# Adaptive-norm transformer layers with attention, MLP, convolution and forget-gate attention

A Trainium2 kernel in raw Bass, and a series of changes to it. Each change is traced through the code, then its result is given.

The kernel keeps the residual stream in `x_t` as eight tiles `X[k]` of 128 rows by 512 tokens, and runs one layer after another over it. Each weight product is three float32r matmuls (`mm3`) over high and low halves of both operands, accumulated in one of eight PSUM banks and, in the `gemm` functions, read out by an `evac` function. Every instruction is recorded by `Engine.put` with the tickets (semaphore, count) it must wait for; buffers and banks carry the tickets of their last readers in `.rel`, and `barrier()` gathers the last tickets of the four compute engines and the stores before memory is reused. Conditioning columns in `mods` come from `ada` jobs, which load rows into `ada_raws` and reduce them on the Vector engine, paced by `ada_rate` at each `take`. `Norm` gathers squares in `acc` and, for layer norms, sums in `dsum`, with `shift` first subtracting a per-token value from all eight tiles.

## The inputs

The reference program's inputs, by name, type and shape:

~~~text
x: float32 [1, 512, 1024]
c: float32 [1, 1024]
ada_w: float32 [1, 1024, 6144]
ada_b: float32 [1, 6144]
norm1_g: float32 [1, 1024]
norm2_g: float32 [1, 1024]
w_in: float32 [1, 1024, 4352]
attn_sinks: float32 [1, 8]
rel_bias: float32 [32, 16]
w_branch_a: float32 [1, 512, 1024]
w_branch_b: float32 [1, 512, 1024]
w_out: float32 [1, 1024, 1024]
w_mlp_in: float32 [1, 1024, 4096]
w_mlp_out: float32 [1, 4096, 1024]
final_g: float32 [1024]
c_2: float32 [1, 1024]
w_ada_2: float32 [2, 1024, 6144]
b_ada_2: float32 [2, 6144]
conv_w_in_2: float32 [1, 1024, 3072]
conv_w_2: float32 [1, 3, 1024]
conv_w_out_2: float32 [1, 1024, 1024]
w_ada_kv_2: float32 [1024, 2048]
b_ada_kv_2: float32 [2048]
w_k_2: float32 [1024, 1024]
w_v_2: float32 [1024, 1024]
w_f_2: float32 [1024, 16]
b_f_2: float32 [16]
attn_w_q_2: float32 [1, 1024, 1024]
attn_w_o_2: float32 [1, 1024, 1024]
ffn_w_gate_2: float32 [2, 1024, 2816]
ffn_w_up_2: float32 [2, 1024, 2816]
ffn_w_down_2: float32 [2, 2816, 1024]
ln1_g_2: float32 [2, 1024]
ln1_b_2: float32 [2, 1024]
ln2_g_2: float32 [2, 1024]
ln2_b_2: float32 [2, 1024]
~~~

## The kernel

This version passes the check below. Parts that the changes do not touch are left out, as marked.

~~~python
import math
from contextlib import ExitStack
import numpy as np
import concourse.bass as bass
from concourse import mybir
F = mybir.dt.float32
R = mybir.dt.float32r
ALU = mybir.AluOpType
ACT = mybir.ActivationFunctionType
P = 128
T = 512
D = 1024
KT = D // P
NEG = -1.0e30
LOW = -3.0e38
RMS_EPS = 1e-6
LN_EPS = 1e-5
ALPHA = math.sqrt(2.0)
QSCALE = 0.125
NW = 2
NRAW = 2
FF1 = 4096
FF2 = 2816
VECS = [("ada_b", 48), ("norm1_g", 8), ("norm2_g", 8), ("final_g", 8), ("b_ada_2", 96), ("b_ada_kv_2", 16),
        ("ln1_g_2", 16), ("ln1_b_2", 16), ("ln2_g_2", 16), ("ln2_b_2", 16), ("conv_w_2", 24)]
VCOL = {}
# ... lines 27 to 30 left out
NV = _n
C_ID, C_ONE, C_MASK, C_HEAD = 0, 128, 256, 768
NC = 784
SKEW = P * 648
# ... lines 35 to 52 left out
class Bind:
    def matmul(self, *a, **k):
        return lambda e: e.matmul(*a, **k)
    def transpose(self, *a, **k):
        return lambda e: e.transpose(*a, **k)
    def activation(self, *a, **k):
        return lambda e: e.activation(*a, **k)
    def tensor_tensor(self, *a, **k):
        return lambda e: e.tensor_tensor(*a, **k)
    def tensor_scalar(self, *a, **k):
        return lambda e: e.tensor_scalar(*a, **k)
    def tensor_copy(self, *a, **k):
        return lambda e: e.tensor_copy(*a, **k)
    def scalar_tensor_tensor(self, *a, **k):
        return lambda e: e.scalar_tensor_tensor(*a, **k)
    def tensor_tensor_reduce(self, *a, **k):
        return lambda e: e.tensor_tensor_reduce(*a, **k)
    def tensor_tensor_scan(self, *a, **k):
        return lambda e: e.tensor_tensor_scan(*a, **k)
    def reciprocal(self, *a, **k):
        return lambda e: e.reciprocal(*a, **k)
    def memset(self, *a, **k):
        return lambda e: e.memset(*a, **k)
    def dma(self, sem, *a, **k):
        return lambda e: e.dma_start(*a, **k).then_inc(sem, 16)
BIND = Bind()
class Engine:
    def __init__(self, sem, serial=False):
        self.sem, self.count, self.ops, self.seen, self.serial = sem, 0, [], {}, serial
    def put(self, waits, fn, inc=True):
        need = {}
        stack = [waits, self.last() if self.serial and self.count else None]
        while stack:
            w = stack.pop()
            if isinstance(w, list):
                stack.extend(w)
            elif w is not None:
                sem, value = w
                if value > self.seen.get(id(sem), 0):
                    self.seen[id(sem)] = value
                    need[id(sem)] = sem
        self.ops.append(([(s, self.seen[k]) for k, s in need.items()], fn(BIND), inc))
        if inc:
            self.count += 1
        return (self.sem, self.count)
    def last(self):
        return (self.sem, self.count)
    def replay(self, eng):
        for waits, fn, inc in self.ops:
            for sem, value in waits:
                eng.wait_ge(sem, value)
            ins = fn(eng)
            if inc:
                ins.then_inc(self.sem, 1)
class Buf:
    def __init__(self, ap, rel=None):
        self.ap, self.rel = ap, list(rel or [])
class Ring:
    def __init__(self, bufs):
        self.bufs, self.n = bufs, 0
    def next(self):
        self.n += 1
        return self.bufs[(self.n - 1) % len(self.bufs)]
class DmaSem:
    def __init__(self, sem):
        self.sem, self.count = sem, 0
def build(nc, a, out_t, scratch):
    ctx = ExitStack()
    with ctx:
        names = [0]
        def sb(stack, shape, dt):
            names[0] += 1
            return stack.enter_context(nc.sbuf_tensor(f"t{names[0]}", [P] + shape, dt))
        def semaphore(name):
            return ctx.enter_context(nc.semaphore(name))
        pe, act, dve, pool, sp = (Engine(semaphore(f"s_{n}"), n == "pool") for n in ("pe", "act", "dve", "pool", "sp"))
        ndma = [0]
        def dsem():
            ndma[0] += 1
            return DmaSem(semaphore(f"d{ndma[0]}"))
        stores = []
        def dma(ds, waits, dst, src):
            ds.count += 16
            s = ds.sem
            sp.put(waits, lambda e: e.dma(s, dst, src), inc=False)
            return (s, ds.count)
        def pool_dma(ds, waits, dst, src):
            ds.count += 16
            s = ds.sem
            pool.put(waits, lambda e: e.dma(s, dst, src), inc=False)
            return (s, ds.count)
        def barrier():
            return [e.last() for e in (pe, act, dve, pool)] + list(stores)
        psum = [Buf(ctx.enter_context(nc.psum_tensor(f"ps{i}", [P, T], F))) for i in range(8)]
        x_t = sb(ctx, [KT, T], F)
        raw = sb(ctx, [NRAW, 2048], F)
        WH = sb(ctx, [NW, 2048], R)
        WL = sb(ctx, [NW, 2048], R)
# ... lines 151 to 164 left out
        X = [Buf(x_t[:, k, :]) for k in range(KT)]
# ... lines 166 to 175 left out
        def load_x(waits):
            for hf in range(2):
                k0 = 4 * hf
                xload[hf] = dma(dx[hf], waits, x_t[:, k0:k0 + 4, :],
                                a["x_t"][k0 * P:(k0 + 4) * P, :].rearrange("(kt p) n -> p kt n", p=P))
                for k in range(k0, k0 + 4):
# ... lines 182 to 185 left out
        def plan_A(w, r0, c0, n):
            plan.extend(("A", w, r0 + 512 * s, c0) for s in range(n))
        def plan_B(w, c0):
            plan.append(("B", w, 0, c0))
# ... lines 190 to 234 left out
            def __init__(self, ap, rel):
                self.ap, self.rel, self.sem, self.busy = ap, list(rel), dsem(), False
            def take(self):
                assert not self.busy
                self.busy = True
                return self
            def done(self, tickets):
                self.rel, self.busy = tickets, False
        raws = [Raw(raw[:, i, :], []) for i in range(NRAW)]
        ada_sems = [DmaSem(semaphore(f"ada{i}")) for i in range(6)]
# ... lines 245 to 248 left out
        SHAPE = {"A": (4, 512), "B": (8, 256), "C": (2, 1024)}
# ... lines 250 to 308 left out
        def take(kind, w, r0, c0):
            n = state["take"]
            assert plan[n] == (kind, w, r0, c0), (plan[n], kind, w, r0, c0)
            ready_for(n)
            ahead(n + 1)
            ada_credit[0] += ada_rate[0]
            ada_step(int(ada_credit[0]))
            ada_credit[0] %= 1
            ada_load()
            state["take"] += 1
            s = Slot()
            kt, nn = SHAPE[kind]
            b = n % NW
            s.hi = WH[:, b, :].rearrange("p (kt n) -> p kt n", kt=kt)
            s.lo = WL[:, b, :].rearrange("p (kt n) -> p kt n", kt=kt)
            s.ready = w_conv.pop(n)
            s.b = b
            return s
        def release(s, ticket):
            w_rel[s.b] = [ticket]
        ada = []
        ada_pending = []
        cs_ready = [None]
        cs_last = [None]
        mod_raw = {}
        def ada_jobs(name, row0, nrows, col0, which):
            for r in range(0, nrows, 256):
                ada.append((name, row0 + r, col0 + r // P, which))
        def silu_c(landed):
            r = ada_raws[-1].take()
            t = act.put([landed, r.rel], lambda e: e.activation(r.ap[:, 0:D], csb[:, :], ACT.Sigmoid))
            t = dve.put([t], lambda e: e.tensor_tensor(csb[:, :], csb[:, :], r.ap[:, 0:D], ALU.mult))
            r.done([t])
            cs_ready[0] = t
        cs_now = [0]
        ada_hold = [False]
        ada_queue = [dma]
        def ada_memory(stack, n, rel):
            assert not ada_pending
            ada_hold[0] = False
            ada_raws[:] = [Raw(sb(stack, [2048], F)[:, :], rel) for _ in range(n)]
            for r, sem in zip(ada_raws, ada_sems[:3] if ada_queue[0] is dma else ada_sems[3:]):
                r.sem = sem
        def ada_end():
            ada_step()
            ada_raws[:] = []
        def ada_load():
            while ada and not ada_hold[0]:
                free = [r for r in ada_raws if not r.busy]
                if not free:
                    return
                if ada[0][3] != cs_now[0]:
                    if ada_pending:
                        return
                    silu_c(dma(d_cs, [cs_last[0]], csb[:, :], a["c_b2"]))
                    cs_now[0] = ada[0][3]
                name, row, col, _ = ada.pop(0)
                r = free[0].take()
                src = a[name][row:row + 256, :].rearrange("(a p) k -> p a k", p=P)
                ada_pending.append((r, ada_queue[0](r.sem, r.rel, r.ap.rearrange("p (a k) -> p a k", a=2), src), col))
        def ada_step(most=100):
            while ada_pending and most:
                most -= 1
                r, landed, col = ada_pending.pop(0)
                t = None
                for i in range(2):
                    v = r.ap[:, i * D:(i + 1) * D]
                    t = dve.put([landed, cs_ready[0]], lambda e: e.tensor_tensor_reduce(
                        out=v, in0=v, in1=csb[:, :], scale=1.0, scalar=0.0, op0=ALU.mult, op1=ALU.add,
                        accum_out=mods[:, col + i:col + i + 1]))
                r.done([t])
                cs_last[0] = t
                mod_raw[col] = t
        def ada_until(col_end, col0):
            need = range(col0, col_end, 2)
            while not all(c in mod_raw for c in need):
                assert ada_pending or not ada_hold[0]
                ada_load()
                ada_step(1)
            return [mod_raw[c] for c in need]
        def mod_bias(col0, n, vcol):
            w = ada_until(col0 + n, col0)
            return dve.put([w, t_vec], lambda e: e.tensor_tensor(
                mods[:, col0:col0 + n], mods[:, col0:col0 + n], vec[:, vcol:vcol + n], ALU.add))
        def mcol(v, k):
            return mods[:, v * 8 + k:v * 8 + k + 1]
        def vcol(name, k):
            return vec[:, VCOL[name] + k:VCOL[name] + k + 1]
        def mm3(bank, w_hi, w_lo, h_hi, h_lo, first, last, waits, inc):
            pe.put(waits, lambda e: e.matmul(bank, w_hi, h_hi, start=first, stop=False), inc=False)
            pe.put([], lambda e: e.matmul(bank, w_hi, h_lo, start=False, stop=False), inc=False)
            return pe.put([], lambda e: e.matmul(bank, w_lo, h_hi, start=False, stop=last), inc=inc)
        def gemm_A(w, r0, c0, nslots, rhs, bset, evac, last="i", mid=None):
            banks = [psum[4 * bset + i] for i in range(4)]
            done = [None] * 4
            def tile(sl, i, kt, first, final, waits):
                hi, lo, tk = rhs(kt)
                c = slice(i * P, (i + 1) * P)
                return mm3(banks[i].ap[:, :], sl.hi[:, kt % 4, c], sl.lo[:, kt % 4, c], hi, lo, first, final,
                           [sl.ready, tk, waits], final or (kt % 4 == 3 and i == 3))
            for s in range(nslots):
                sl = take("A", w, r0 + 512 * s, c0)
                final = s == nslots - 1
                ks = range(4 * s, 4 * s + 4)
                if final and last == "i":
                    for i in range(4):
                        for kt in ks:
                            done[i] = tile(sl, i, kt, kt == 0, kt == ks[3], banks[i].rel if kt == 0 else None)
                        if i == 3:
                            release(sl, done[3])
                        if i == 1 and mid:
                            mid()
                        evac(i, banks[i], done[i])
                else:
                    for kt in ks:
                        for i in range(4):
                            done[i] = tile(sl, i, kt, kt == 0, final and kt == ks[3], banks[i].rel if kt == 0 else None)
                    release(sl, done[3])
                    if final:
                        for i in range(4):
                            evac(i, banks[i], done[i])
        def gemm_B(w, c0, rhs, ring, evac):
            sl = take("B", w, 0, c0)
            for i in range(2):
# ... lines 433 to 441 left out
                evac(i, bank, t)
        def gemm_V(w, c0, lhs, ring, evac):
            sl = take("B", w, 0, c0)
            for pair in range(2):
                bank = ring.next()
                for hf in range(2):
                    tok = slice((2 * pair + hf) * P, (2 * pair + hf + 1) * P)
                    o = bank.ap[:, 256 * hf:256 * hf + 256]
                    for kt in range(8):
                        hi, lo, tk = lhs(kt)
                        t = mm3(o, hi[:, tok], lo[:, tok], sl.hi[:, kt, :], sl.lo[:, kt, :], kt == 0, kt == 7,
                                [sl.ready, tk, bank.rel if kt == 0 and hf == 0 else None], kt == 7)
                        if kt % 2:
                            yield
                if pair == 1:
                    release(sl, t)
                evac(pair, bank, t)
        def run(gen):
            for _ in gen or ():
                pass
        def chain(*gens):
            for g in gens:
                yield from g
        def split(src, hi_ap, lo_ap, waits, hi_waits):
            hi = act.put([waits, hi_waits], lambda e: e.activation(hi_ap, src, ACT.Copy))
            lo = dve.put([waits, hi, hi_waits], lambda e: e.tensor_tensor(lo_ap, src, hi_ap.bitcast(F), ALU.subtract))
            return [hi, lo]
        col4 = cols[:, 56:64]
        col_rel = []
        class Norm:
            def __init__(self, stack, rel, layer, adder=dve):
                self.adder = adder
                self.ahead = adder is dve
                m = [Buf(sb(stack, [T], F)[:, :], rel) for _ in range(6)] if stack is not None else rel
                self.acc, self.rs, self.sq = m[0], m[1], Ring(m[2:4])
                self.tm = Ring(m[4:6])
                self.layer = layer
                if layer:
                    self.s, self.dsum = m[4], m[5]
                self.t = self.td = self.late = None
            spare = 7
            def shift(self):
                t = pe.put([xt[0], psum[self.spare].rel, t_cst], lambda e: e.matmul(
                    psum[self.spare].ap[:, :], ones, X[0].ap, start=True, stop=True))
                t = act.put([t, self.s.rel], lambda e: e.activation(self.s.ap, psum[self.spare].ap[:, :], ACT.Copy, scale=8.0))
                psum[self.spare].rel = [t]
                for k in range(KT):
                    xt[k] = [dve.put([t, xt[k]], lambda e: e.tensor_tensor(X[k].ap, X[k].ap, self.s.ap, ALU.subtract))]
                self.sums(0)
            def add(self, k):
                if k or not self.layer:
                    self.sums(k)
            def sums(self, k):
                if self.layer:
                    if self.td is None:
                        self.td = pool.put([xt[k], self.dsum.rel], lambda e: e.tensor_copy(self.dsum.ap, X[k].ap))
                    else:
                        self.td = pool.put([xt[k], self.td], lambda e: e.tensor_tensor(
                            self.dsum.ap, self.dsum.ap, X[k].ap, ALU.add))
                if self.t is None:
                    self.t = act.put([xt[k], self.acc.rel], lambda e: e.activation(self.acc.ap, X[k].ap, ACT.Square))
                    return
                b = self.sq.next()
                t = act.put([xt[k], b.rel], lambda e: e.activation(b.ap, X[k].ap, ACT.Square))
                self.flush()
                def late():
                    self.t = self.adder.put([t, self.t], lambda e: e.tensor_tensor(self.acc.ap, self.acc.ap, b.ap, ALU.add))
                    b.rel = [self.t]
                self.late = late
# ... lines 511 to 514 left out
            def finish(self, eps):
                self.flush()
                if self.ahead:
                    ahead(state["take"] + 1)
                q, d, r = psum[3], psum[7], psum[5]
                dg = self.rs
                blocks = [slice(i * P, (i + 1) * P) for i in range(4)]
                w = [self.t, self.td, q.rel, t_cst]
                for i, c in enumerate(blocks):
                    t = pe.put(w, lambda e: e.matmul(q.ap[:, i:i + 1], self.acc.ap[:, c], ones[:, 0:1], start=True, stop=True))
                if self.layer:
                    for i, c in enumerate(blocks):
# ... lines 527 to 549 left out
        def halves(t):
            return (t[:, 0, :, :], t[:, 1, :, :])
        HH = halves(H_t)
        Ht = [[] for _ in range(KT)]
        Hrel = [[]]
        def rhs_H(k):
            return HH[0][:, k, :], HH[1][:, k, :], Ht[k]
        cA, cB, cC, cD, cE, cF = (cols[:, 8 + 8 * i:16 + 8 * i] for i in range(6))
        def modulated(nm, k, src, waits, A, B, cw, dst, rel):
            b = nm.sq.next()
            t = act.put([waits, cw, b.rel], lambda e: e.activation(
# ... lines 561 to 567 left out
        def mod8(v):
            return mods[:, 8 * v:8 * v + 8]
        def vec8(name, l=0):
            return vec[:, VCOL[name] + 8 * l:VCOL[name] + 8 * l + 8]
        def fold(A, B, w, v_shift, v_scale, g, b):
            t = dve.put([w, t_vec], lambda e: e.scalar_tensor_tensor(
                out=A, in0=mod8(v_scale), scalar=1.0, in1=g, op0=ALU.add, op1=ALU.mult))
            if b is None:
                return [t, dve.put([w], lambda e: e.tensor_copy(B, mod8(v_shift)))]
            t2 = dve.put([w, t_vec], lambda e: e.scalar_tensor_tensor(
                out=B, in0=mod8(v_scale), scalar=1.0, in1=b, op0=ALU.add, op1=ALU.mult))
            return [t, dve.put([t2], lambda e: e.tensor_tensor(B, B, mod8(v_shift), ALU.add))]
# ... lines 580 to 592 left out
        def renorm(nm, eps, hs, xA, xB, xw, x_eng=None):
# ... lines 594 to 620 left out
            if late:
                late[0](late[1])
        def scaled(dst, src, f):
            return dve.put([t_vec], lambda e: e.tensor_scalar(dst, src, f, None, ALU.mult))
        def residual(k, bank, tk, gate, w, nm=None):
            xt[k] = [dve.put([tk, xt[k], w], lambda e: e.scalar_tensor_tensor(
                out=X[k].ap, in0=bank.ap[:, :], scalar=gate, in1=X[k].ap, op0=ALU.mult, op1=ALU.add))]
            bank.rel = xt[k]
            if nm is not None:
                nm.add(k)
# ... lines 631 to 634 left out
        OFF = {"causal": [0, 128, 384, 768], "swa": [0, 128, 384, 640]}
        class Head:
            pass
        def scores(h, ab):
# ... lines 639 to 645 left out
            for i in range(4):
                k0 = 0 if h.kind == "causal" else max(0, i - 1) * P
                n = (i + 1) * P - k0
                N = max(256, n)
# ... lines 650 to 754 left out
        SEQ = {"causal": ["v0", "t2", "v1", "t3", "+t0", "v2", "+t1", "v3"],
               "swa": ["v0", "v1", "+t0", "v2", "v3", "+t1"]}
        LEAD = {"causal": [8, 8, 8, 9, 10, 11, 12, 12], "swa": [10, 11, 12, 12, 12, 13]}
        NORM = {"causal": 1, "swa": 0}
# ... lines 759 to 854 left out
        KV = [Buf(sb(ph, [6144], R), rel1) for _ in range(2)]
        pt_t = sb(ph, [2, 1280], R)
        def k_view(b):
            return b.ap[:, 0:4096].rearrange("p (s h n) -> p s h n", s=2, h=4)
        def v_view(b):
            return b.ap[:, 4096:6144].rearrange("p (s t n) -> p s t n", s=2, t=4)
        def zero_halves(b, rel):
            tks = []
            kv = k_view(b)
            for s in range(2):
                for odd in range(2):
                    r = slice(0, 64) if odd else slice(64, 128)
                    v = kv[r, s, odd::2, :].bitcast(F)
                    tks.append(pool.put(rel, lambda e, v=v: e.memset(v, 0.0)))
            return tks
        def attn_bufs(rel, pt):
            ab = AttnBufs()
            xf = x_t[:, :, :].rearrange("p k n -> p (k n)")
            ab.sp = Ring([Buf(xf[:, 0:1280], rel), Buf(xf[:, 1280:2560], rel)])
            ab.bias = Ring([Buf(xf[:, 2560:3072], rel), Buf(xf[:, 3072:3584], rel)])
            ab.stats = Ring([Buf(stat[:, 0, :, :], rel), Buf(stat[:, 1, :, :], rel)])
            ab.pt = (pt[:, 0, :], pt[:, 1, :])
            ab.pt_rel = [list(rel) for _ in range(4)]
            return ab
# ... lines 879 to 900 left out
        def evac_v(b, ready):
            def f(pair, bank, tk):
                vv = v_view(b)
                src = bank.ap[:, :].rearrange("p (t n) -> p t n", t=2)
                ready[pair] = split(src, vv[:, 0, 2 * pair:2 * pair + 2, :], vv[:, 1, 2 * pair:2 * pair + 2, :], [tk], b.rel)
                bank.rel = ready[pair]
            return f
        def group_heads(kv, zero, q, q_ready, k_ready, v_ready, t0, make):
            kk, vv = k_view(kv), v_view(kv)
            hs = []
            for n in range(4):
                h = Head()
                h.kind, h.sink, h.extra, h.pt_ready, h.after = "causal", None, None, {}, lambda: None
                p = t0 + n // 2
                h.q = (q[:, 0, p, :], q[:, 1, p, :])
                h.q_ready = lambda p=p: q_ready[p]
                h.k = (kk[:, 0, n, :], kk[:, 1, n, :])
                h.k_ready = lambda n=n: [k_ready[n], zero]
                c = slice((n // 2) * P, (n // 2 + 1) * P)
                h.v = (lambda j, c=c: vv[:, 0, j, c], lambda j, c=c: vv[:, 1, j, c])
                h.v_ready = lambda: [v_ready[0], v_ready[1]]
                h.r0 = 64 * (n % 2)
                h.o = h.q
                make(h, n)
                hs.append(h)
            return hs
# ... lines 927 to 980 left out
        def free_kv(kv, h):
            def after():
                kv.rel = [h.done]
            h.after = after
# ... lines 985 to 987 left out
        def release_bias(h):
            h.bias_buf.rel = [h.bias_done]
# ... lines 990 to 1010 left out
            def make(h, n, g=g):
                h.start = bias_loader(h, 8 + 4 * g + n, 512)
# ... lines 1013 to 1027 left out
        MG = sb(ph, [2, KT, T], R)
# ... lines 1029 to 1039 left out
        def rhs_of(t, ready):
            return lambda k: (t[:, 0, k, :], t[:, 1, k, :], ready[k])
        for hf in range(2):
            sgs, ms = [None] * 4, [None] * 4
            def evac_sig(i, bank, tk):
                b = sg_r.next()
                t = act.put([tk, b.rel], lambda e: e.activation(b.ap, bank.ap[:, :], ACT.Sigmoid))
                bank.rel = [t]
                sgs[i] = (b, t)
            def evac_ya(i, bank, tk):
                b, t = sgs[i]
                m = m_r.next()
                t = dve.put([tk, t, m.rel], lambda e: e.tensor_tensor(m.ap, bank.ap[:, :], b.ap, ALU.mult))
                bank.rel = [t]
                b.rel = [t]
                ms[i] = (m, t)
            def evac_yb(i, bank, tk):
                b, t = sgs[i]
                y = y_r.next()
                m, tm_ = ms[i]
                t = dve.put([tk, t, y.rel], lambda e: e.tensor_tensor(y.ap, bank.ap[:, :], b.ap, ALU.mult))
# ... lines 1061 to 1064 left out
                k = 4 * hf + i
                MGt[k] = split(m.ap, MG[:, 0, k, :], MG[:, 1, k, :], [t], rel2)
                m.rel = MGt[k]
            if hf:
                gemm_A("w_in", 0, 2304 + 512 * hf, 2, rhs_H, 0, evac_sig)
            else:
                for i, (b, t) in enumerate(first_gate):
                    sgs[i] = (b, act.put([t], lambda e: e.activation(b.ap, b.ap, ACT.Sigmoid)))
            gemm_A("w_branch_a", 0, 512 * hf, 1, rhs_of(Qa, oa_ready), 1, evac_ya)
            gemm_A("w_in", 0, 3328 + 512 * hf, 2, rhs_H, 0, evac_sig)
            gemm_A("w_branch_b", 0, 512 * hf, 1, rhs_of(Qb, ob_ready), 1, evac_yb)
        Hrel[0] = [pe.last()]
        t_g1 = mod_bias(16, 8, VCOL["ada_b"] + 16)
        nm = Norm(None, sg_r.bufs + y_r.bufs, False)
        for hf in range(2):
            ada_hold[0] = True
            if hf:
                t_mod = mod_bias(24, 16, VCOL["ada_b"] + 24)
                w2 = fold(cA, cB, t_mod, 3, 4, vec8("norm2_g"), None)
            gemm_A("w_out", 0, 512 * hf, 2, rhs_of(MG, MGt), hf, lambda i, bank, tk, hf=hf: residual(
                4 * hf + i, bank, tk, mcol(2, 4 * hf + i), t_g1, nm), "k" if hf == 0 else "i")
        rms_h(nm, [w2], cA, cB)
        ada_end()
        rel3 = barrier()
        ph.close()
        outer.close()
        ph = ExitStack()
        ada_memory(ph, 3, rel3)
        nm = Norm(ph, rel3, False)
        ada_rate[0] = 1.6
        AC = [sb(ph, [2, 4, T], R) for _ in range(2)]
        f_r = Ring([Buf(sb(ph, [T], F)[:, :], rel3) for _ in range(4)])
        ac_rel = [rel3, rel3]
        def mlp_in(f):
            act_t = AC[f % 2]
            ready = [None] * 4
            def evac(i, bank, tk):
                b = f_r.next()
                t = act.put([tk, b.rel], lambda e: e.activation(b.ap, bank.ap[:, :], ACT.Relu))
                bank.rel = [t]
                t = pool.put([t], lambda e: e.tensor_tensor(b.ap, b.ap, b.ap, ALU.mult))
                ready[i] = split(b.ap, act_t[:, 0, i, :], act_t[:, 1, i, :], [t], ac_rel[f % 2])
                b.rel = ready[i]
            gemm_A("w_mlp_in", 0, 512 * f, 2, rhs_H, 0, evac)
            return rhs_of(act_t, ready)
        def mods2(l, part, n):
            return mod_bias(48 + 48 * l + part, n, VCOL["b_ada_2"] + 48 * l + part)
        V0 = 6
        for f in range(FF1 // 512):
            r = mlp_in(f)
            end = f == FF1 // 512 - 1
            if f == 0:
                t_mod = mod_bias(40, 8, VCOL["ada_b"] + 40)
            if f == FF1 // 512 - 2:
                ada_hold[0] = True
            if end:
                t_m2 = mods2(0, 0, 48)
                wx = scaled(cC, vec8("final_g"), ALPHA)
                w2 = fold(cE, cF, t_m2, V0, V0 + 1, vec8("final_g"), None)
                wz = dve.put([], lambda e: e.memset(cD, 0.0))
            for hf in range(2):
                gemm_A("w_mlp_out", 512 * f, 512 * hf, 1, r, hf if end else 1 - hf, lambda i, bank, tk, hf=hf: residual(
                    4 * hf + i, bank, tk, mcol(5, 4 * hf + i), t_mod, nm if end else None), "i" if hf else "k")
            ac_rel[f % 2] = [pe.last()]
        Hrel[0] = [pe.last()]
        renorm(nm, rmse, [(cE, cF, w2, HH, Ht, Hrel[0])], cC, cD, [wx, wz])
        ada_end()
        rel4 = barrier()
        ph.close()
        ph = ExitStack()
        ada_memory(ph, 3, rel4)
        nm = Norm(ph, rel4, True)
        ada_rate[0] = 1.6
        YC = sb(ph, [2, KT, T], R)
        g_r = Ring([Buf(sb(ph, [T], F)[:, :], rel4) for _ in range(4)])
        u_r = Ring([Buf(sb(ph, [T + 2], F)[:, :], rel4) for _ in range(2)])
        c_r = Ring([Buf(sb(ph, [T], F)[:, :], rel4) for _ in range(4)])
        for b in u_r.bufs:
            b.rel = [pool.put([rel4], lambda e, b=b: e.memset(b.ap[:, 0:2], 0.0))]
        YCt = [None] * KT
        for hf in range(2):
            gs, cs = [None] * 4, [None] * 4
            def evac_gc(i, bank, tk):
                b = g_r.next()
                t = act.put([tk, b.rel], lambda e: e.activation(b.ap, bank.ap[:, :], ACT.Copy))
                bank.rel = [t]
                gs[i] = (b, t)
            def evac_v2(i, bank, tk):
                k = 4 * hf + i
                b, t = gs[i]
                u, c = u_r.next(), c_r.next()
                t = dve.put([tk, t, u.rel], lambda e: e.tensor_tensor(u.ap[:, 2:T + 2], bank.ap[:, :], b.ap, ALU.mult))
                bank.rel = [t]
# ... lines 1158 to 1177 left out
        def ln1_cols(l, t_m):
            V = 6 + 6 * l
            return [fold(cA, cB, t_m, V + 3, V + 4, vec8("ln1_g_2", l), vec8("ln1_b_2", l)),
                    [scaled(cC, vec8("ln1_g_2", l), ALPHA), scaled(cD, vec8("ln1_b_2", l), ALPHA)]]
# ... lines 1182 to 1185 left out
        def ln1_h(nm, w):
            renorm(nm, lne, [(cA, cB, w[0], HH, Ht, Hrel[0])], cC, cD, w[1])
# ... lines 1188 to 1191 left out
        def nothing():
            pass
        def ffn2(l, t_m, before, nm, AC, rel, rings, n):
            V = 6 + 6 * l
# ... lines 1196 to 1216 left out
            def res(hf, nm):
                return lambda i, bank, tk: residual(4 * hf + i, bank, tk, mcol(V + 5, 4 * hf + i), t_m, nm)
# ... lines 1219 to 1236 left out
            for f in range(5):
# ... lines 1238 to 1244 left out
                for hf in range(2):
                    gemm_A(f"down{l}", 512 * f, 512 * hf, 1, r, hf, res(hf, nm if f == 4 else None),
                           "i" if hf or f == 4 else "k", nm.shift if f == 4 and not hf else None)
                ac_rel[n % 2] = [pe.last()]
            Hrel[0] = [pe.last()]
        ph = ExitStack()
        Q2 = sb(ph, [2, KT, T], R)
        inner = ExitStack()
        KVt = sb(inner, [12288], R)
        top = ExitStack()
        nm = Norm(top, rel5, True)
        AC = [KVt[:, 4096 * i:4096 * (i + 1)].rearrange("p (s k n) -> p s k n", s=2, k=4) for i in range(2)]
        V1 = 12
        g2, b2 = vec8("ln2_g_2"), vec8("ln2_b_2")
        w_fox = []
        def fox_cols():
            t_kv = mod_bias(144, 16, VCOL["b_ada_kv_2"])
            t_m3 = mods2(1, 0, 48)
            w_fox.extend([fold(cA, cB, t_m3, V1, V1 + 1, g2, b2), fold(cC, cD, t_kv, 18, 19, g2, b2),
                          [scaled(cE, g2, ALPHA), scaled(cF, b2, ALPHA)], t_m3])
        wfh, wfl = KVt[:, 8192:8320], KVt[:, 8320:8448]
        tw = split(wfr[:, :], wfh, wfl, [t_wf], rel5)
        ffn2(0, t_m2, fox_cols, nm, AC, rel5, top, 0)
        t_m3 = w_fox[3]
        hq = KVt[:, 0:8192].rearrange("p (s k n) -> p s k n", s=2, k=KT)
        hq = (hq[:, 0, :, :], hq[:, 1, :, :])
        hqt = [None] * KT
        rel6 = [pe.last()]
        renorm(nm, lne, [(cA, cB, w_fox[0], hq, hqt, rel6), (cC, cD, w_fox[1], HH, Ht, Hrel[0])], cE, cF, w_fox[2])
        d_sx = dsem()
        t_spill = dma(d_sx, [xt[k] for k in range(KT)], scratch["x"][:, :].rearrange("(kt p) n -> p kt n", p=P), x_t[:, :, :])
        stores.append(t_spill)
        q_ready = [None] * KT
        xf = x_t[:, :, :].rearrange("p k n -> p (k n)")
        relx = [t_spill]
        AF = xf[:, 2560:3072]
        z1, z2, z3 = (xf[0:16, 512 * i:512 * (i + 1)] for i in range(3))
        fr = xf[0:16, 3072:3584]
        e1 = xf[0:16, 3584:4096]
        fF = xf[0:16, 1536:2048]
        fhi = KVt[:, 8448:8960]
        fgate = {}
        def forget():
            bank = psum[0]
            for k in range(KT):
                hi, lo, tk = rhs_H(k)
                t = mm3(bank.ap[0:16, :], wfh[:, 16 * k:16 * k + 16], wfl[:, 16 * k:16 * k + 16], hi, lo, k == 0, k == 7,
                        [tw, tk, bank.rel], True)
            t = act.put([t, relx], lambda e: e.activation(z1, bank.ap[0:16, :], ACT.Identity, bias=small[0:16, 8:9]))
            bank.rel = [t]
            tz1 = t
            t = act.put([t, relx], lambda e: e.activation(e1, z1, ACT.Abs))
            t = act.put([t], lambda e: e.activation(e1, e1, ACT.Exp, scale=-1.0))
            t = dve.put([t, relx], lambda e: e.tensor_scalar(z2, e1, 2.0, None, ALU.add))
            t = dve.put([t], lambda e: e.reciprocal(z2, z2))
            t = pool.put([t], lambda e: e.tensor_tensor(e1, e1, z2, ALU.mult))
            t = pool.put([t], lambda e: e.tensor_tensor(z2, e1, e1, ALU.mult))
            t = pool.put([t, relx], lambda e: e.tensor_scalar(z3, z2, 2.0 / 17, 2.0 / 15, ALU.mult, ALU.add))
            for n in range(13, 0, -2):
                t = pool.put([t], lambda e: e.tensor_tensor(z3, z3, z2, ALU.mult))
                t = pool.put([t], lambda e: e.tensor_scalar(z3, z3, 2.0 / n, 1.0, ALU.add, ALU.mult))
            t = pool.put([t], lambda e: e.tensor_tensor(z3, z3, e1, ALU.mult))
            t2 = pool.put([t], lambda e: e.memset(z2, 1.0))
            fgate.update(t=t, t2=t2, z=tz1)
        def forget_sums():
            t, t2, tz1 = fgate["t"], fgate["t2"], fgate["z"]
            t = dve.put([t, tz1], lambda e: e.scalar_tensor_tensor(out=z1, in0=z1, scalar=0.0, in1=z3, op0=ALU.min, op1=ALU.subtract))
            t = dve.put([t, t2, relx], lambda e: e.tensor_tensor_scan(fr, z2, z1, 0.0, ALU.mult, ALU.add))
            thi = act.put([t], lambda e: e.activation(fhi[0:16, :], fr, ACT.Copy))
            t_lo = dve.put([thi], lambda e: e.tensor_tensor(z3, fr, fhi[0:16, :].bitcast(F), ALU.subtract))
            t_hi = act.put([thi, relx], lambda e: e.activation(fF, fhi[0:16, :].bitcast(F), ACT.Copy))
            fgate.update(lo=t_lo, hi=t_hi)
        for hf in range(2):
            gemm_A("attn_w_q_2", 0, 512 * hf, 2, lambda k: (hq[0][:, k, :], hq[1][:, k, :], hqt[k]), hf,
                   evac_q(Q2, q_ready, 4 * hf, rel6),
                   mid=forget if hf else None)
        q_done = [pe.last()]
        rel7 = barrier()
        top.close()
        pt_t = sb(inner, [2, 1280], R)
        KV = [Buf(KVt[:, 6144 * i:6144 * (i + 1)], q_done) for i in range(2)]
        AFr = Ring([Buf(sb(inner, [T], R), rel7) for _ in range(2)])
        BF = sb(inner, [T], R)
        kb_ready = [{k: None for k in range(4)} for _ in range(2)]
        vb_ready = [{k: None for k in range(2)} for _ in range(2)]
        run(gemm_B("w_k_2", 0, rhs_H, G_ring, evac_k(KV[0], kb_ready[0])))
        forget_sums()
        KV[1].rel = [q_done, fgate["hi"], fgate["lo"]]
        tz = pool.put([relx], lambda e: e.memset(AF, 0.0))
        tzb = pool.put([rel7], lambda e: e.memset(BF[:, :].bitcast(F), 0.0))
        ft = []
        for r in (64, 96):
            ft.append(pool.put([tz], lambda e, r=r: e.memset(AF[r:r + 16, :], 1.0)))
        for r in (0, 32):
            ft.append(pool.put([tzb], lambda e, r=r: e.memset(BF[r:r + 16, :].bitcast(F), 1.0)))
        ft.append(act.put([tz, fgate["hi"]], lambda e: e.activation(AF[0:16, :], fF, ACT.Copy)))
        ft.append(act.put([tz, fgate["lo"]], lambda e: e.activation(AF[32:48, :], z3, ACT.Copy)))
        ft.append(act.put([tzb, fgate["hi"]], lambda e: e.activation(BF[64:80, :], fF, ACT.Copy, scale=-1.0)))
        ft.append(act.put([tzb, fgate["lo"]], lambda e: e.activation(BF[96:112, :], z3, ACT.Copy, scale=-1.0)))
        zeroed = [zero_halves(KV[0], KV[0].rel), []]
        rel8 = [rel7, t_spill, ft, fgate["lo"]]
        ab = attn_bufs(rel8, pt_t)
        run(gemm_V("w_v_2", 0, rhs_H, G_ring, evac_v(KV[0], vb_ready[0])))
        fox = []
        for g in range(4):
            kv = KV[g % 2]
            def make(h, n, g=g):
                hd = 4 * g + n
                def start():
                    if hd >= 2:
                        fox[hd - 2].af.rel = [fox[hd - 2].s_done]
                    b = AFr.next()
                    t = pool.put([ft, b.rel], lambda e: e.tensor_scalar(
                        b.ap[:, :], AF, hmask[:, hd:hd + 1], 1.0, ALU.mult, ALU.mult))
                    h.extra = (b.ap[:, :], BF[:, :], [t, ft])
                    h.bias_ready = None
                    h.bias = lambda q: maskT[:, 128 * (3 - q):512]
                    h.af = b
                    if hd == 1:
                        zeroed[1].extend(zero_halves(KV[1], KV[1].rel))
                h.start = start
            fox += group_heads(kv, zeroed[g % 2], Q2, q_ready, kb_ready[g % 2], vb_ready[g % 2], 2 * g, make)
            free_kv(kv, fox[-1])
        o_ready = [None] * KT
        def w_o(g, kts, sl, banks, evac=None, mid=None):
            for i in range(2):
                c = slice(i * P, (i + 1) * P)
                for kt in kts:
                    tk = mm3(banks[i].ap[:, :], sl.hi[:, kt, c], sl.lo[:, kt, c], Q2[:, 0, kt, :], Q2[:, 1, kt, :],
                             kt == 0, kt == 7, [sl.ready, o_ready[kt], banks[i].rel if kt == 0 else None], kt == kts[-1])
                    yield
                if i == 1 and kts[-1] == 7:
                    release(sl, tk)
                if i == 1 and mid:
                    mid()
                if evac:
                    evac(2 * g + i, banks[i], tk)
        first_o = {}
        def early_o():
            yield
            for t_ in range(6):
                o_ready[t_] = [fox[2 * t_].out_ready, fox[2 * t_ + 1].out_ready]
            first_o["sl"] = take("B", "attn_w_o_2", 0, 0)
            yield from w_o(0, range(6), first_o["sl"], psum[6:8])
        attend(fox, ab, chain(*(kv_gemm(g, "w_k_2", 256 * g, "w_v_2", 256 * g, rhs_H, KV[g % 2]) for g in (1, 2, 3)),
                              early_o()), [8] * 2 + [7] * 10 + [3] * 4)
        for t_ in (6, 7):
            o_ready[t_] = [fox[2 * t_].out_ready, fox[2 * t_ + 1].out_ready]
        Hrel[0] = [pe.last()]
        rel9 = barrier()
        d_rx = dsem()
        t = dma(d_rx, rel9, x_t[:, :, :], scratch["x"][:, :].rearrange("(kt p) n -> p kt n", p=P))
        for k in range(KT):
            xt[k] = [t]
        inner.close()
        top = ExitStack()
        nm = Norm(top, rel9, True)
        nm.spare = 3
        w_ln1 = ln1_cols(1, t_m3)
        def o_res(k, bank, tk):
            residual(k, bank, tk, mcol(V1 + 2, k), t_m3, nm)
        run(w_o(0, (6, 7), first_o["sl"], psum[6:8], o_res, nm.shift))
        for g, banks in ((1, (0, 1)), (2, (2, 4)), (3, (6, 0))):
            sl = take("B", "attn_w_o_2", 0, 256 * g)
            run(w_o(g, range(8), sl, [psum[b] for b in banks], o_res))
        ln1_h(nm, w_ln1)
        rel10 = barrier()
        top.close()
        ph.close()
        ph = ExitStack()
        nm = Norm(ph, rel10, True)
        AC = [sb(ph, [2, 4, T], R) for _ in range(2)]
        ffn2(1, t_m3, nothing, nm, AC, rel10, ph, 4)
        renorm(nm, lne, [], vec8("ln2_g_2", 1), vec8("ln2_b_2", 1), t_vec, ACT)
        d_o = dsem()
        for k in range(0, KT, 2):
            t_out = dma(d_o, [xt[k], xt[k + 1]], out_t[k * P:(k + 2) * P, :].rearrange("(kt p) n -> p kt n", p=P),
                        x_t[:, k:k + 2, :])
        ph.close()
        assert state["take"] == len(plan) and not ada and not ada_pending
        finals = [t_out] + stores
        block = ctx.enter_context(nc.Block())
        @block.sync
        def _(eng):
            sp.replay(eng)
            last = {}
            for sem, value in finals:
                last[id(sem)] = (sem, max(value, last.get(id(sem), (sem, 0))[1]))
            for sem, value in last.values():
                eng.wait_ge(sem, value)
        @block.tensor
        def _(eng):
            pe.replay(eng)
        @block.scalar
        def _(eng):
            act.replay(eng)
        @block.vector
        def _(eng):
            dve.replay(eng)
        @block.gpsimd
        def _(eng):
            pool.replay(eng)
def kernel(**inputs):
# ... lines 1448 to 1450 left out
    def cols(v):
        return np.asarray(v).reshape(-1, P).T
# ... lines 1453 to 1479 left out
    for n, v in arrays.items():
        feeds[f"in_{n}"] = v
        aps[n] = nc.dram_tensor(f"in_{n}", v.shape, mybir.dt.from_np(v.dtype), kind="ExternalInput").ap()
    out_t = nc.dram_tensor("out_t", (D, T), F, kind="ExternalOutput").ap()
    scratch = {"skew": nc.dram_tensor("skew", (16, SKEW), F, kind="Internal").ap(),
               "x": nc.dram_tensor("x_keep", (D, T), F, kind="Internal").ap()}
# ... lines 1486 to 1489 left out
~~~

## The check

Each version is built for the chip and then run in the instruction-level simulator with its race detector on. The run must end, and the outputs must be finite and agree with the reference within bounds. A version can fail by a data race (a PSUM bank conflict among them), a semaphore race, a deadlock, NaN or inf, wrong values, a read of memory that it has not written, or a refusal by the build. The simulator fills memory that was never written with NaN and refuses most reads of bytes that still belong to an earlier tile.

## Change 1, to the kernel above

~~~diff
--- before.py
+++ after.py
@@ -1077,8 +1077,8 @@
         t_g1 = mod_bias(16, 8, VCOL["ada_b"] + 16)
         nm = Norm(None, sg_r.bufs + y_r.bufs, False)
         for hf in range(2):
-            ada_hold[0] = True
             if hf:
+                ada_hold[0] = True
                 t_mod = mod_bias(24, 16, VCOL["ada_b"] + 24)
                 w2 = fold(cA, cB, t_mod, 3, 4, vec8("norm2_g"), None)
             gemm_A("w_out", 0, 512 * hf, 2, rhs_of(MG, MGt), hf, lambda i, bank, tk, hf=hf: residual(
@@ -1091,7 +1091,7 @@
         ph = ExitStack()
         ada_memory(ph, 3, rel3)
         nm = Norm(ph, rel3, False)
-        ada_rate[0] = 1.6
+        ada_rate[0] = 1.4
         AC = [sb(ph, [2, 4, T], R) for _ in range(2)]
         f_r = Ring([Buf(sb(ph, [T], F)[:, :], rel3) for _ in range(4)])
         ac_rel = [rel3, rel3]
@@ -1115,9 +1115,8 @@
             end = f == FF1 // 512 - 1
             if f == 0:
                 t_mod = mod_bias(40, 8, VCOL["ada_b"] + 40)
-            if f == FF1 // 512 - 2:
+            if end:
                 ada_hold[0] = True
-            if end:
                 t_m2 = mods2(0, 0, 48)
                 wx = scaled(cC, vec8("final_g"), ALPHA)
                 w2 = fold(cE, cF, t_m2, V0, V0 + 1, vec8("final_g"), None)
~~~

The change sets `ada_hold[0]` later in both the `w_out` loop and the `mlp_in` loop, and lowers `ada_rate[0]` from 1.6 to 1.4. Two things are to be checked: whether every column job that `mod_bias(24, ...)` and `mods2(0, 0, 48)` need is loaded or pending once the hold is set, and whether every issued `ada` load is consumed before `ada_raws` memory is given up.

`ada_load` pops `ada` from the front, so the loaded jobs are always a prefix of one list. In the `w_out` loop the hold now falls after the two takes of `hf` 0. Those takes may refill buffers, so the prefix at `mod_bias(24, 16, ...)` cannot be shorter than before. Needed jobs still pending there are drained by `ada_step(1)` in `ada_until`.

`mods2(0, 0, 48)` needs 24 jobs. Each `f` has four takes. From `mod_bias(40, 8, ...)` to the new hold there are 2 + 24 + 2 = 28 takes, worth 28 × 1.4 = 39.2 steps. The starting version reached its hold after 24 takes, worth 24 × 1.6 = 38.4 steps. Three buffers cover the at most two steps of a take, so the lower rate with the later hold keeps the supply.

A load enters `ada_pending` as it is issued. `ada_end` calls `ada_step()` with `most=100`, so both reductions of every entry are put, each waiting on `landed`. Only then is `ada_raws` emptied. `barrier()` follows and includes `dve.last()`, so every load has landed and been read before the memory that `ph.close()` frees is written again.

Verdict: it passes the check.

Result: the version passed the check.

## Change 2, to the kernel above

~~~diff
--- before.py
+++ after.py
@@ -479,12 +479,11 @@
                 if layer:
                     self.s, self.dsum = m[4], m[5]
                 self.t = self.td = self.late = None
-            spare = 7
             def shift(self):
-                t = pe.put([xt[0], psum[self.spare].rel, t_cst], lambda e: e.matmul(
-                    psum[self.spare].ap[:, :], ones, X[0].ap, start=True, stop=True))
-                t = act.put([t, self.s.rel], lambda e: e.activation(self.s.ap, psum[self.spare].ap[:, :], ACT.Copy, scale=8.0))
-                psum[self.spare].rel = [t]
+                t = pe.put([xt[0], psum[7].rel, t_cst], lambda e: e.matmul(
+                    psum[7].ap[:, :], ones, X[0].ap, start=True, stop=True))
+                t = act.put([t, self.s.rel], lambda e: e.activation(self.s.ap, psum[7].ap[:, :], ACT.Copy, scale=8.0))
+                psum[7].rel = [t]
                 for k in range(KT):
                     xt[k] = [dve.put([t, xt[k]], lambda e: e.tensor_tensor(X[k].ap, X[k].ap, self.s.ap, ALU.subtract))]
                 self.sums(0)
@@ -1366,7 +1365,7 @@
             fox += group_heads(kv, zeroed[g % 2], Q2, q_ready, kb_ready[g % 2], vb_ready[g % 2], 2 * g, make)
             free_kv(kv, fox[-1])
         o_ready = [None] * KT
-        def w_o(g, kts, sl, banks, evac=None, mid=None):
+        def w_o(g, kts, sl, banks, evac=None):
             for i in range(2):
                 c = slice(i * P, (i + 1) * P)
                 for kt in kts:
@@ -1375,8 +1374,6 @@
                     yield
                 if i == 1 and kts[-1] == 7:
                     release(sl, tk)
-                if i == 1 and mid:
-                    mid()
                 if evac:
                     evac(2 * g + i, banks[i], tk)
         first_o = {}
@@ -1399,14 +1396,18 @@
         inner.close()
         top = ExitStack()
         nm = Norm(top, rel9, True)
-        nm.spare = 3
         w_ln1 = ln1_cols(1, t_m3)
         def o_res(k, bank, tk):
             residual(k, bank, tk, mcol(V1 + 2, k), t_m3, nm)
-        run(w_o(0, (6, 7), first_o["sl"], psum[6:8], o_res, nm.shift))
+        run(w_o(0, (6, 7), first_o["sl"], psum[6:8], o_res))
         for g, banks in ((1, (0, 1)), (2, (2, 4)), (3, (6, 0))):
             sl = take("B", "attn_w_o_2", 0, 256 * g)
-            run(w_o(g, range(8), sl, [psum[b] for b in banks], o_res))
+            gen = w_o(g, range(8), sl, [psum[b] for b in banks], o_res)
+            if g == 1:
+                for _ in range(4):
+                    next(gen)
+                nm.shift()
+            run(gen)
         ln1_h(nm, w_ln1)
         rel10 = barrier()
         top.close()
~~~

The change fixes `shift` on `psum[7]` and moves its second-layer call from inside the first `w_o` group to after four steps of group 1. Two things are to be checked: whether `psum[7]` is drained before the matmul in `shift` writes it, and whether every `sums(k)` read of `X[k]` follows the subtraction that `shift` makes there.

Group 0 runs to its end first. Its second `evac` calls `residual` for k = 1, which reads `psum[7]` and sets `bank.rel = xt[k]`. The matmul in `shift` waits on `psum[7].rel`, and the four steps of group 1 write `psum[0]`. The bank is drained and no open sum is touched.

`residual` ends with `nm.add(k)`. For a layer norm k = 0 is skipped, but k = 1 runs `sums(1)` before `shift`. There `self.td` is None, so Pool is given `e.tensor_copy(self.dsum.ap, X[k].ap)`, a read of `X[1]`.

`shift` then subtracts in place on DVE with waits `[t, xt[k]]`. For k = 1 these are the ACT copy and the DVE residual. The ACT count also covers the `Square` of `X[1]`, but neither ticket is Pool's, and `self.s.rel` is `rel9`, taken before the copy. The overview page of the Trainium skill says engines run in parallel and synchronize only through semaphores. DVE may overwrite `X[1]` while Pool reads it: a data race.

`acc` and `dsum` also hold `X[1]` unshifted, a second fault, but the detector stops the run before outputs are compared.

Verdict: it fails with a data race.

Result: the version failed with a data race.

~~~text
RaceCondition: Single-core race (core 0)
WRITE(t1) without proper synchronization with prior op READ(t1) which is Pool instruction #307, but this WRITE is only synchronized with Pool instructions through #306.
Prior Instruction I-16772 :  PL TensorCopy wait:S[s_pe]>=968 out=[dt.float32@t100_set:[[512, 128], [1, 512]]] in=[dt.float32@t1_set+512:[[4096, 128], [1, 512]]]  update:S[s_pool]++1
Current Instruction I-15469 : DVE TensorTensor wait:S[s_dve]>=1354 out=[dt.float32@t1_set+512:[[4096, 128], [1, 512]]] in=[dt.float32@t1_set+512:[[4096, 128], [1, 512]], dt.float32@t99_set:[[512, 128], [1, 512]]] op=AluOpType.subtract  update:S[s_dve]++1
~~~

## Change 3, to the kernel above

~~~diff
--- before.py
+++ after.py
@@ -347,7 +347,7 @@
             assert not ada_pending
             ada_hold[0] = False
             ada_raws[:] = [Raw(sb(stack, [2048], F)[:, :], rel) for _ in range(n)]
-            for r, sem in zip(ada_raws, ada_sems[:3] if ada_queue[0] is dma else ada_sems[3:]):
+            for r, sem in zip(ada_raws, ada_sems):
                 r.sem = sem
         def ada_end():
             ada_step()
@@ -365,7 +365,7 @@
                 name, row, col, _ = ada.pop(0)
                 r = free[0].take()
                 src = a[name][row:row + 256, :].rearrange("(a p) k -> p a k", p=P)
-                ada_pending.append((r, ada_queue[0](r.sem, r.rel, r.ap.rearrange("p (a k) -> p a k", a=2), src), col))
+                ada_pending.append((r, dma(r.sem, r.rel, r.ap.rearrange("p (a k) -> p a k", a=2), src), col))
         def ada_step(most=100):
             while ada_pending and most:
                 most -= 1
@@ -479,12 +479,11 @@
                 if layer:
                     self.s, self.dsum = m[4], m[5]
                 self.t = self.td = self.late = None
-            spare = 7
             def shift(self):
-                t = pe.put([xt[0], psum[self.spare].rel, t_cst], lambda e: e.matmul(
-                    psum[self.spare].ap[:, :], ones, X[0].ap, start=True, stop=True))
-                t = act.put([t, self.s.rel], lambda e: e.activation(self.s.ap, psum[self.spare].ap[:, :], ACT.Copy, scale=8.0))
-                psum[self.spare].rel = [t]
+                t = pe.put([xt[0], psum[7].rel, t_cst], lambda e: e.matmul(
+                    psum[7].ap[:, :], ones, X[0].ap, start=True, stop=True))
+                t = act.put([t, self.s.rel], lambda e: e.activation(self.s.ap, psum[7].ap[:, :], ACT.Copy, scale=8.0))
+                psum[7].rel = [t]
                 for k in range(KT):
                     xt[k] = [dve.put([t, xt[k]], lambda e: e.tensor_tensor(X[k].ap, X[k].ap, self.s.ap, ALU.subtract))]
                 self.sums(0)
~~~

The change issues all `ada` loads through `dma` with semaphores taken from the start of `ada_sems`, and fixes `shift` on `psum[7]` in place of `self.spare`. Two things are to be checked: whether each reused `ada_sems` entry has only one load in flight across `ada_memory` calls, and whether `psum[7]` holds no unread product at each call of `shift`.

`zip(ada_raws, ada_sems)` gives the three buffers of each printed `ada_memory` call the first three semaphores. A `Raw` is busy from `take()` until `r.done([t])`, where `t` is a reduction that waited on `landed`, and its next load waits on `r.rel`. Between phases `ada_end` drains `ada_pending`, and `rel3` or `rel4`, which hold `dve.last()`, become the new `rel`. Each semaphore has at most one load in flight, issued from SP.

In `ffn2` the `shift` call sits in a `gemm_A` with bank set 0, which fills `psum[0]` to `psum[3]`, so `psum[7]` is no part of that group. In `w_o` it differs. `nm.spare = 3` is still assigned, but `shift` no longer reads it. Group 0 uses `psum[6:8]`, and for `i` = 1 its six early and two late `mm3` have summed the k = 1 product in `psum[7]` when `mid()` runs, one step before `evac`.

The matmul in `shift` has `start=True` and replaces that sum by `ones` times `X[0].ap`. `residual(1)` then waits on `xt[1]`, which follows the overwrite, so it reads the replacement without a race. `X[1]` loses its attention term, and the output values are wrong.

Verdict: it gives wrong values.

Result: the version gave wrong values.

~~~text
output 0 (1, 512, 1024): relative error 3.223e-02 (under 2e-2 is asked for); farthest at (0, 454, 140): 0.4590930640697479 for 1.378871202468872
~~~
